# A change to a kernel

A Trainium2 kernel in raw Bass. Each change is traced through the code before it is run; then its result is given, and at the end why.

## The inputs

From the reference program:

~~~python
D_MODEL = 1024
BATCH = 1
SEQ = 1024
DEPTH = 1
CHUNK = 64
POOL_WIDTH = D_MODEL // 2
POOL_WINDOWS = (2, 4, 8, 16)
N_POOL_GROUPS = len(POOL_WINDOWS)
POOL_GROUP = POOL_WIDTH // N_POOL_GROUPS
ATTN_WIDTH = D_MODEL - POOL_WIDTH
HEAD_DIM = 64
N_HEADS = ATTN_WIDTH // HEAD_DIM
Q_BLOCK = 128
IN_WIDTH = POOL_WIDTH + 3 * ATTN_WIDTH + N_HEADS
N_EXPERTS = 32
TOP_K = 4
D_EXPERT = D_MODEL
SWIGLU_LIMIT = 7.0
SWIGLU_ALPHA = 1.702
EXPERT_BLOCK = 128
RMS_EPS = 1e-5
kernel_name = 'hybrid_pool_fox_moe_block'
_drawn_inputs = setup_inputs
def setup_inputs(seed: int = 0) -> dict:
    key = jax.random.key(seed)
    ks = jax.random.split(key, 16)
    f32 = jnp.float32
    L = DEPTH
    def nrm(k, shape, scale):
        return jax.random.normal(k, shape, f32) * scale
    return {
        'x': nrm(ks[0], (BATCH, SEQ, D_MODEL), 1.0),
        'g_mix': 1.0 + nrm(ks[1], (L, D_MODEL), 0.05),
        'w_in': nrm(ks[2], (L, D_MODEL, IN_WIDTH), D_MODEL ** -0.5),
        'b_forget': 2.0 + nrm(ks[3], (L, N_HEADS), 0.5),
        'w_pool': nrm(ks[4], (L, N_POOL_GROUPS, POOL_GROUP, POOL_GROUP), POOL_GROUP ** -0.5),
        'pool_scale': 1.0 + nrm(ks[5], (L, POOL_WIDTH), 0.1),
        'w_out': nrm(ks[6], (L, D_MODEL, D_MODEL), D_MODEL ** -0.5),
        'g_ffn': 1.0 + nrm(ks[7], (L, D_MODEL), 0.05),
        'w_router': nrm(ks[8], (L, D_MODEL, N_EXPERTS), D_MODEL ** -0.5),
        'b_router': nrm(ks[9], (L, N_EXPERTS), 0.01),
        'w_up': nrm(ks[10], (L, N_EXPERTS, D_MODEL, 2 * D_EXPERT), D_MODEL ** -0.5),
        'b_up': nrm(ks[11], (L, N_EXPERTS, 2 * D_EXPERT), 0.01),
        'w_down': nrm(ks[12], (L, N_EXPERTS, D_EXPERT, D_MODEL), D_EXPERT ** -0.5),
        'b_down': nrm(ks[13], (L, N_EXPERTS, D_MODEL), 0.01),
        'g_final': 1.0 + nrm(ks[14], (D_MODEL,), 0.05),
    }
def setup_inputs(seed=0):
    import zlib
    import numpy as np
    out = dict(_drawn_inputs(seed))
    spreads = {}
    factors = {'b_up': 8.0, 'b_down': 8.0}
    for name, (base, spread) in spreads.items():
        noise = np.random.default_rng([zlib.crc32(name.encode()), seed]).standard_normal(out[name].shape)
        drawn = base * np.exp(spread * noise) if base else spread * noise
        out[name] = __import__('jax').numpy.asarray(drawn.astype(out[name].dtype))
    for name, factor in factors.items():
        out[name] = (out[name] * factor).astype(out[name].dtype)
    return out
~~~

## The kernel

This version passes the check below. Parts that the changes do not touch are left out, as marked.

~~~python
from contextlib import ExitStack
import numpy as np
import concourse.bass as bass
from concourse import mybir
F32 = mybir.dt.float32
BF16 = mybir.dt.bfloat16
I32 = mybir.dt.int32
U32 = mybir.dt.uint32
ALU = mybir.AluOpType
ACT = mybir.ActivationFunctionType
AX = mybir.AxisListType
P = 128
D = 1024
S = 1024
KT = D // P
NT = S // P
PW = 512
NG = 4
PAD = 16
AW = 512
HD = 64
NH = AW // HD
NE = 32
TOPK = 4
# ... lines 25 to 27 left out
NEG = -1.0e30
CW = 512
NCH = 6
SLOTS = 192
# ... lines 32 to 34 left out
ROW = D + NE
class Map:
    def __init__(self, nc, at, end):
        self.nc, self.at, self.end = nc, at, end
    def take(self, name, shape, dt, at=None):
        size = 1
        for n in shape[1:]:
            size *= n
        size *= 2 if dt == BF16 else 4
        off = self.at if at is None else at
        if at is None:
            self.at += (size + 31) // 32 * 32
            assert self.at <= self.end, (name, self.at, self.end)
        return self.nc.alloc_sbuf_tensor_at(name, shape, dt, offset=off)
def build(nc, x, g_mix, w_in, b_forget, w_pool, pool_scale, w_out, g_ffn, w_router, b_router,
          w_up, b_up, w_down, b_down, g_final, ident_in, out, phases=9, dbg=None):
    ctx = ExitStack()
    with ctx:
        def sem(name):
            return ctx.enter_context(nc.semaphore(name))
        x_rows = x.rearrange("b s d -> (b s) d")
        out_rows = out.rearrange("b s d -> (b s) d")
        qk_d = nc.dram_tensor("qk_d", [2, AW, S], F32).ap()
        v_d = nc.dram_tensor("v_d", [S, AW], F32).ap()
        negc_d = nc.dram_tensor("negc_d", [NH, S], F32).ap()
        yp_d = nc.dram_tensor("yp_d", [PW, S], F32).ap()
        h2g_d = nc.dram_tensor("h2g_d", [S, ROW], F32).ap()
        acc_d = nc.dram_tensor("acc_d", [S, D], F32).ap()
        keep = Map(nc, (nc.sbuf_base + 31) // 32 * 32, nc.sbuf_usable_end)
        raw = [keep.take(f"weights{i}", [P, KT, CW], F32) for i in range(NCH)]
        ident = keep.take("ident", [P, P], F32)
        identb = keep.take("identb", [P, P], BF16)
        one = keep.take("one", [P, 1], F32)
        epsb = keep.take("eps", [P, 1], F32)
        top = keep.at
        end = nc.sbuf_usable_end // 32 * 32
        def phase():
            return Map(nc, top, end)
        ps = ctx.enter_context(nc.psum_tensor("ps", [P, 8 * 512], F32))
        psum = [ps[:, i * 512:(i + 1) * 512] for i in range(8)]
        psum2 = [ps[:, i * 1024:(i + 1) * 1024] for i in range(4)]
        s_raw = [sem(f"chunk_landed{i}") for i in range(NCH)]
        s_pd = sem("item_chunk_used")
        def cols(w, c0, n=CW):
            return w[:, c0:c0 + n].rearrange("(k p) n -> p k n", p=P)
        def item_chunk(e, c):
            w, c0 = (w_up, (0, D, CW, D + CW)[c]) if c < 4 else (w_down, (c - 4) * CW)
            return w[0, bass.ds(e, 1), :, c0:c0 + CW].rearrange("e (k p) n -> p (e k) n", p=P)
        w_in0 = w_in[0]
# ... lines 84 to 102 stand in the diff
        bfc = m.take("b_forget_col", [NH, 1], F32)
        rc = m.take("rcount", [P, PAD], F32)
        sqj = m.take("square_dump", [P, D], BF16)
        ssq = m.take("ssq", [P, NT], F32)
        rst = m.take("rstd", [P, 2 * NT], F32)
# ... lines 108 to 117 left out
        s_g = sem("proj_group")
# ... lines 119 to 125 left out
        s_rc = sem("rcount_set")
# ... lines 127 to 136 left out
        with nc.Block() as block:
            @block.sync
            def _(sp):
                sp.dma_start(xt[0][:], x_rows[0:P, :]).then_inc(s_x[0], 16)
                sp.dma_start(ident[:], ident_in).then_inc(s_c, 16)
                sp.dma_start(grow[:], g_mix.to_broadcast([P, D])).then_inc(s_c, 16)
                sp.dma_start(xt[1][:], x_rows[P:2 * P, :]).then_inc(s_x[1], 16)
                sp.dma_start(raw[0][:], pro_chunks[0]).then_inc(s_raw[0], 16)
                for i in range(2, NT):
                    sp.wait_ge(s_xn, i - 1)
                    sp.dma_start(xt[i % 2][:], x_rows[i * P:(i + 1) * P, :]).then_inc(s_x[i % 2], 16)
                sp.dma_start(wf[:], cols(w_in0, PW + 3 * AW, NH)).then_inc(s_c2, 16)
                sp.dma_start(bfc[:], b_forget.rearrange("o h -> h o"), allow_slow_non_contiguous=True).then_inc(s_c2, 16)
                sp.dma_start(psc[:], pool_scale[0].rearrange("(g p) -> p g", p=P),
                             allow_slow_non_contiguous=True).then_inc(s_c2, 16)
# ... lines 152 to 166 stand in the diff
                        dst = v_d[n * P:(n + 1) * P, :]
                    else:
                        ft, half = divmod(n - N_Q, 2)
                        dst = qk_d[ft // 4, (ft % 4) * P:(ft % 4 + 1) * P, half * 512:half * 512 + 512]
                    pool.dma_start(dst, stage[slot % 4][:]).then_inc(s_st[slot % 4], 16)
# ... lines 172 to 182 left out
            def evac(eng, n):
                eng.wait_ge(s_g, n + 1)
                if N_U <= n < N_Q:
                    g, half = divmod(n - N_U, 2)
                    if g >= 2:
                        eng.wait_ge(s_uv, POOL_DONE[g - 2])
                    dst = ubuf[g % 2][:, PAD + half * 512:PAD + half * 512 + 512]
                else:
                    slot = n if n < N_U else n - 8
                    if slot >= 4:
                        eng.wait_ge(s_st[slot % 4], 16 * (slot // 4))
                    dst = stage[slot % 4][:]
                scale = HD ** -0.5 if N_Q <= n < N_Q + 8 else 1.0
                if n % 2 == 0:
                    eng.activation(dst, psum[n % 4][:], ACT.Copy, scale=scale).then_inc(s_ge[0], 1)
                else:
                    eng.tensor_scalar(dst, psum[n % 4][:], scale, None, ALU.mult).then_inc(s_ge[1], 1)
            @block.scalar
            def _(act):
                act.wait_ge(s_eps, 2)
                def squares(i):
# ... lines 204 to 206 left out
                    act.activation(sqj[:], xt[i % 2][:], ACT.Square, accum_out=ssq[:, i:i + 1]).then_inc(s_sq, 1)
                    act.wait_ge(s_sq, 2 * i + 1)
                    act.activation(rst[:, i:i + 1], ssq[:, i:i + 1], ACT.Sqrt, bias=epsb[:],
                                   scale=1.0 / D).then_inc(s_sq, 1)
                squares(0)
                for i in range(NT):
# ... lines 213 to 215 left out
                    act.activation(hT[:, 0:4, i * P:(i + 1) * P],
                                   psum[4][:].rearrange("p (k t) -> p k t", k=4), ACT.Copy).then_inc(s_he[0], 1)
# ... lines 218 to 220 left out
                act.activation(identb[:], ident[:], ACT.Copy).then_inc(s_id, 1)
# ... lines 222 to 241 left out
            def _(dve):
# ... lines 243 to 277 left out
                for g in range(NG):
# ... lines 279 to 284 left out
                    src, w = u, 1
                    for lev in range(g + 1):
                        dst = usum[lev % 2]
# ... lines 288 to 294 left out
                        src, w = dst, 2 * w
# ... lines 296 to 313 left out
            def _(pe):
# ... lines 315 to 318 left out
                def v_group(i):
                    bank_free(i)
                    if i == 0:
                        pe.wait_ge(s_raw[0], 16)
# ... lines 323 to 327 left out
                    last.then_inc(s_g, 1)
                def pool_product(g):
# ... lines 330 to 333 left out
                    for half in range(2):
                        if g >= 1:
                            pe.wait_ge(s_pe, 2 * (g - 1) + half + 1)
                        pe.matmul(psum[6 + half][:], wp[:, g, :], p[:, PAD + half * 512:PAD + half * 512 + 512],
                                  start=True, stop=True).then_inc(s_pm, 1)
                for i in range(NT):
                    pe.wait_ge(s_xn, i + 1)
                    for b in range(2):
                        if i >= 1:
                            pe.wait_ge(s_he[b], i)
                        for j in range(4):
                            k = 4 * b + j
                            last = pe.transpose(psum[4 + b][:, j * P:(j + 1) * P], xn[i % 2][:, k * P:(k + 1) * P], ident[:])
# ... lines 347 to 351 left out
                for half in range(2):
                    for k in range(KT):
                        last = pe.matmul(psum[6 + half][0:NH, :], wf[:, k, :], hT[:, k, half * 512:half * 512 + 512],
                                         start=(k == 0), stop=(k == KT - 1))
                    last.then_inc(s_f, 1)
                for n in range(N_U, GRP):
                    c, (t, half) = 1 + (n - N_U) // 8, divmod((n - N_U) % 8, 2)
                    if t == 0 and half == 0:
                        pe.wait_ge(s_raw[c], 16)
                    bank_free(n)
                    for k in range(KT):
                        last = pe.matmul(psum[n % 4][:], raw[c][:, k, t * P:(t + 1) * P],
                                         hT[:, k, half * 512:half * 512 + 512], start=(k == 0), stop=(k == KT - 1))
                    last.then_inc(s_g, 1)
                    if half == 1 and n >= N_U + 5 and (n - N_U - 5) // 2 < NG:
                        pool_product((n - N_U - 5) // 2)
# ... lines 368 to 390 stand in the diff
        s_rr = sem("row_sum_inv_done")
        s_Pn = [sem("prob_low_normed"), sem("prob_high_normed")]
        s_T = sem("prob_transposed")
# ... lines 394 to 399 stand in the diff
                def load_head(h, s):
                    q = bass.ds(h * HD, HD)
                    sp.dma_start(QC[s][0:HD], qk_d[0, q]).then_inc(s_ld[s], 16)
# ... lines 403 to 560 stand in the diff
        brr = m.take("b_router_row", [P, NE], F32)
        bdn = m.take("b_down_sb", [NE, D], F32)
        lg = m.take("router_logits", [P, NE], F32)
        top8 = m.take("top8", [P, 8], F32)
# ... lines 565 to 567 left out
        tiny = m.take("tiny", [P, 8], F32)
        gat = m.take("gates", [P, TOPK], F32)
        ohe = m.take("one_hot", [P, TOPK, NE], F32)
        ohg = m.take("one_hot_gate", [P, TOPK, NE], F32)
        gtt = m.take("gates_t", [NE, P], F32)
# ... lines 573 to 575 left out
        s_xr = [sem(f"x_res_landed{i}") for i in range(2)]
        s_og = sem("out_proj_done")
        s_x2 = sem("x2_done")
        s_xs = sem("x2_squares")
        s_xi = sem("x2_rstd")
        s_ex = sem("gate_exp_done")
        s_rv = sem("router_dve")
        s_h2 = sem("h2_done")
        s_tt = sem("h2_transposed")
        s_te = sem("h2_t_done")
        s_rl = sem("router_product")
        s_gt = sem("gates_transposed")
# ... lines 588 to 595 stand in the diff
            def _(sp):
                sp.dma_start(ypool[:], yp_d.rearrange("(g p) t -> p g t", p=P)).then_inc(s_mc, 16)
                sp.dma_start(gfr[:], g_ffn.to_broadcast([P, D])).then_inc(s_mc, 16)
                for i in range(NT):
                    if i >= 2:
                        sp.wait_ge(s_x2, 2 * (i - 1))
                    sp.dma_start(xr[i % 2][:], x_rows[i * P:(i + 1) * P, :]).then_inc(s_xr[i % 2], 16)
                    if i == 1:
                        sp.dma_start(wr[:], w_router[0].rearrange("(k p) e -> p k e", p=P)).then_inc(s_mc, 16)
                        sp.dma_start(brr[:], b_router.to_broadcast([P, NE])).then_inc(s_mc, 16)
                        sp.dma_start(bdn[:], b_down[0]).then_inc(s_mc, 16)
                for c in range(4, NCH):
                    sp.wait_ge(s_og, 2 * NT)
                    sp.dma_start(raw[c][:], item_chunk(0, c)).then_inc(s_raw[c], 16)
            @block.gpsimd
# ... lines 611 to 668 stand in the diff
                    dve.wait_ge(s_rl, i + 1)
                    dve.tensor_tensor(lg[:], psum[6][:, 0:NE], brr[:], ALU.add).then_inc(s_rv, 1)
                    dve.wait_ge(s_rv, n + 1)
                    dve.max(top8[:], lg[:]).then_inc(s_rv, 1)
                    dve.wait_ge(s_rv, n + 2)
                    dve.tensor_scalar(tiny[:, 0:1], top8[:, 0:1], -1.0, None, ALU.mult).then_inc(s_rv, 1)
                    dve.max_index(ix8[:], top8[:], lg[:]).then_inc(s_rv, 1)
                    dve.wait_ge(s_rv, n + 4)
                    dve.tensor_copy(ixf[:], ix8[:, 0:TOPK]).then_inc(s_rv, 1)
                    dve.wait_ge(s_rv, n + 5)
                    dve.tensor_tensor(ohe[:], ioe[:].unsqueeze(1).to_broadcast([P, TOPK, NE]),
                                      ixf[:].unsqueeze(2).to_broadcast([P, TOPK, NE]), ALU.is_equal).then_inc(s_rv, 1)
                    dve.wait_ge(s_ex, i + 1)
                    dve.reciprocal(tiny[:, 2:3], tiny[:, 1:2]).then_inc(s_rv, 1)
                    dve.wait_ge(s_rv, n + 7)
                    dve.tensor_scalar(gat[:], ex[:], tiny[:, 2:3], None, ALU.mult).then_inc(s_rv, 1)
                    dve.wait_ge(s_rv, n + 8)
                    dve.tensor_tensor(ohg[:], ohe[:], gat[:].unsqueeze(2).to_broadcast([P, TOPK, NE]), ALU.mult).then_inc(s_rv, 1)
# ... lines 687 to 757 stand in the diff
        nit = m.take("item_count", [P, 1], I32)
        tok2 = m.take("token_id", [P, NT, 2], BF16)
        ios = m.take("iota_slot", [P, SLOTS], BF16)
        bup = m.take("b_up_t", [P, 2 * KT, NE], F32)
        moe_at = m.at
# ... lines 763 to 767 left out
        bul = m.take("b_up_rows", [NE, 2 * D], F32)
# ... lines 769 to 776 left out
        with nc.Block() as block:
# ... lines 778 to 781 left out
            def _(pool):
# ... lines 783 to 785 left out
                pool.affine_select(out=tri[:], in_=onb[:], pattern=[[1, P]], compare_op=ALU.is_gt, fill=0.0,
                                   base=0, channel_multiplier=-1).then_inc(s_dc, 1)
                pool.affine_select(out=trif[:], in_=onf[:], pattern=[[1, P]], compare_op=ALU.is_gt, fill=0.0,
                                   base=0, channel_multiplier=-1).then_inc(s_dc, 1)
# ... lines 790 to 819 left out
            def _(dve):
# ... lines 821 to 835 left out
                src = 1
                for q in range(2, 6):
                    dst = 3 - src
                    done(dve.scalar_tensor_tensor(out=sm[:, dst:dst + 1], in0=sm[:, 0:1], scalar=q * SLOTS + 0.5,
                                                  in1=sm[:, src:src + 1], op0=ALU.is_gt, op1=ALU.add))
                    src = dst
# ... lines 842 to 864 left out
        m.at = moe_at
# ... lines 866 to 903 left out
        with nc.Block() as block:
# ... lines 905 to 950 left out
            def x_evac(eng, i, parity):
                for r in range(parity, 4, 2):
                    eng.wait_ge(s_xt, 4 * i + r + 1)
                    dst = xg[:, 2 * r:2 * r + 2, :]
                    src = psum[4 + r][:, 0:2 * SLOTS].rearrange("p (k t) -> p k t", k=2)
# ... lines 956 to 998 left out
            def _(dve):
# ... lines 1000 to 1012 left out
                def index(i):
                    dve.wait_ge(s_ip, i + 2)
                    dve.tensor_scalar(ixs[:], psum[4][:, 0:4].rearrange("p (b a) -> p b a", a=2)[:, :, 0], float(BIGI), None,
                                      ALU.add).then_inc(s_is, 1)
                    dve.wait_ge(s_is, i + 1)
                    dve.tensor_tensor(ixn[:], ixs[:], psum[4][:, 0:4].rearrange("p (b a) -> p b a", a=2)[:, :, 1],
                                      ALU.add).then_inc(s_ix, 1)
# ... lines 1020 to 1072 left out
            def _(pe):
# ... lines 1074 to 1091 left out
                def group(i, w, c):
# ... lines 1093 to 1101 left out
                    src = xg if c < 4 else hid
# ... lines 1103 to 1198 left out
~~~

## The check

Each version is built for the chip and then run in the instruction-level simulator with its race detector on. The run must end, and the outputs must be finite and agree with the reference within bounds. A version can fail by a data race, a semaphore race, a deadlock, NaN or inf, wrong values, a read of memory that it has not written, or a refusal by the build. The simulator fills memory that was never written with NaN and refuses most reads of bytes that still belong to an earlier tile.

## Change 1, to the kernel above

~~~diff
--- before.py
+++ after.py
@@ -84,19 +84,25 @@
         w_out0 = w_out[0]
         pro_chunks = [cols(w_in0, PW + 2 * AW), cols(w_in0, 0), cols(w_in0, PW), cols(w_in0, PW + AW),
                       cols(w_out0, 0), cols(w_out0, CW)]
+        m = Map(nc, end - 4 * 4 * S - 2 * P, end)
+        QC = [m.take(f"q_rows{i}", [P, S], F32) for i in range(2)]
+        KC = [m.take(f"k_rows{i}", [P, S], F32) for i in range(2)]
+        maskb = m.take("mask", [P, P], BF16)
+        s_on = sem("attn_consts")
+        attn_end = end - 4 * 4 * S - 2 * P
         m = phase()
+        m.end = attn_end
         hT = m.take("h_t", [P, KT, S], F32)
+        x_at = m.at
         xt = [m.take(f"xt{i}", [P, D], F32) for i in range(2)]
         xn = [m.take(f"xn{i}", [P, D], F32) for i in range(2)]
+        fz, fabs, fln, negc = [m.take(f"forget_{s}", [NH, S], F32, at=x_at + 4 * D * i)
+                               for i, s in enumerate(("z", "abs", "ln", "neg_c"))]
         grow = m.take("g_mix_row", [P, D], F32)
         ubuf = [m.take(f"u{i}", [P, PAD + S], F32) for i in range(2)]
         usum = [m.take(f"u_sum{i}", [P, PAD + S], F32) for i in range(2)]
         pout = [m.take(f"pool_out{i}", [P, S], F32) for i in range(2)]
         stage = [m.take(f"stage{i}", [P, 512], F32) for i in range(4)]
-        fz = m.take("forget_z", [NH, S], F32)
-        fabs = m.take("forget_abs", [NH, S], F32)
-        fln = m.take("forget_ln", [NH, S], F32)
-        negc = m.take("neg_c", [NH, S], F32)
         wp = m.take("w_pool_sb", [P, NG, P], F32)
         wf = m.take("w_f", [P, KT, NH], F32)
         psc = m.take("pool_scale_col", [P, NG], F32)
@@ -152,15 +158,23 @@
                 sp.dma_start(wp[:], w_pool[0].rearrange("g c d -> c g d")).then_inc(s_c2, 16)
                 for n in range(1, NCH):
                     sp.dma_start(raw[n][:], pro_chunks[n]).then_inc(s_raw[n], 16)
-                for c in range(4):
-                    sp.wait_ge(s_g, NT + 8 * c)
-                    sp.dma_start(raw[c][:], item_chunk(0, c)).then_inc(s_raw[c], 16)
             @block.gpsimd
             def _(pool):
                 pool.memset(epsb[:], EPS).then_inc(s_eps, 1)
                 pool.memset(one[:], 1.0).then_inc(s_eps, 1)
                 for t in range(PAD):
                     pool.memset(rc[:, t:t + 1], 1.0 / (t + 1)).then_inc(s_rc, 1)
+                for s in range(2):
+                    pool.memset(KC[s][HD:P], 0.0).then_inc(s_on, 1)
+                    pool.wait_ge(s_on, 3 * s + 1)
+                    pool.memset(QC[s][HD:P], 0.0).then_inc(s_on, 1)
+                    pool.wait_ge(s_on, 3 * s + 2)
+                    pool.memset(QC[s][HD:HD + 1], 1.0).then_inc(s_on, 1)
+                    pool.wait_ge(s_on, 3 * s + 3)
+                pool.memset(maskb[:], 0.0).then_inc(s_on, 1)
+                pool.wait_ge(s_on, 7)
+                pool.affine_select(out=maskb[:], in_=maskb[:], pattern=[[-1, P]], compare_op=ALU.is_ge,
+                                   fill=NEG, base=0, channel_multiplier=1).then_inc(s_on, 1)
                 def store(n, slot):
                     pool.wait_ge(s_ge[n % 2], n // 2 + 1)
                     if n < N_U:
@@ -368,23 +382,22 @@
         if phases < 2:
             return
         m = phase()
-        m.end = end - 4 * S * 4
-        ya = m.take("y_attn", [P, 4, S], F32, at=m.end)
-        QC = [m.take(f"q_rows{i}", [P, S], F32) for i in range(2)]
-        KC = [m.take(f"k_rows{i}", [P, S], F32) for i in range(2)]
+        m.end = attn_end
+        ya = m.take("y_attn", [P, 4, S], F32)
+        mix_at = m.at
         VH = [m.take(f"v_head{i}", [P, NT, HD], F32) for i in range(2)]
-        pr = [m.take(f"prob{i}", [P, S], F32) for i in range(2)]
-        pt = [m.take(f"prob_t{i}", [P, NT, 2 * P], F32) for i in range(2)]
+        prb = [m.take(f"prob_big{i}", [P, S], F32) for i in range(2)]
+        prs = [m.take(f"prob_small{i}", [P, 512], F32) for i in range(2)]
+        pt = [[m.take(f"prob_t{h}{g}", [P, 2 * g + 2, 2 * P], F32) for g in range(4)] for h in range(2)]
         nmx = m.take("neg_max", [P, 16], F32)
         rsm = m.take("row_sum", [P, 16], F32)
         rrs = m.take("row_sum_inv", [P, 16], F32)
-        maskb = m.take("mask", [P, P], BF16)
         QT = 2 * NT
-        NB = [1] * 4 + [2] * 4
-        TB = 2 * sum(NB)
-        first_bank = [sum(NB[:i]) for i in range(NT)]
+        ORDER = (7, 0, 6, 1, 5, 2, 4, 3)
+        TB = 3 * NT
+        PRODUCT_AT = {4: 3, 5: 0, 8: 2, 9: 1}
+        NPROD = 8
         s_ld = [sem(f"head_landed{i}") for i in range(2)]
-        s_on = sem("attn_consts")
         s_S = sem("logits")
         s_nm = sem("neg_max_done")
         s_P = sem("exp_done")
@@ -394,6 +407,19 @@
         s_E = [sem("pt_even_done"), sem("pt_odd_done")]
         s_O = sem("attn_product")
         s_Oy = sem("y_attn_done")
+        def tile_of(n):
+            return n // NT % 2, ORDER[n % NT]
+        def prob(n):
+            return (prs if n % 2 else prb)[n // 2 % 2]
+        def logits_at(n):
+            return psum[4] if n % 2 else psum2[n // 2 % 2]
+        def banks_until(n):
+            return 3 * (n // 2) + (3 if n % 2 else 2)
+        def banks(n):
+            first, tiles = 3 * (n // 2) + 2 * (n % 2), tile_of(n)[1] + 1
+            return [(first + b, 4 * b, min(4, tiles - 4 * b)) for b in range(1 if n % 2 else 2)]
+        def product_number(h2, g):
+            return 4 * h2 + list(PRODUCT_AT.values()).index(g)
         with nc.Block() as block:
             @block.sync
             def _(sp):
@@ -403,158 +429,161 @@
                     sp.dma_start(KC[s][0:HD], qk_d[1, q]).then_inc(s_ld[s], 16)
                     sp.dma_start(KC[s][HD:HD + 1], negc_d[bass.ds(h, 1), :]).then_inc(s_ld[s], 16)
                     sp.dma_start(VH[s][:], v_d[:, q].rearrange("(k p) d -> p k d", p=P)).then_inc(s_ld[s], 16)
-                sp.wait_ge(s_on, 6)
                 load_head(0, 0)
                 load_head(1, 1)
+                for c in range(4):
+                    sp.dma_start(raw[c][:], item_chunk(0, c)).then_inc(s_raw[c], 16)
                 with sp.Fori(0, NH // 2 - 1) as j:
                     for s in range(2):
-                        sp.wait_ge(s_O, 8 * j + 2 + 4 * (s + 1))
+                        sp.wait_ge(s_O, NPROD * j + NPROD + 4 * (s + 1))
                         load_head(2 * j + 2 + s, s)
             @block.gpsimd
             def _(pool):
-                for s in range(2):
-                    pool.memset(KC[s][HD:P], 0.0).then_inc(s_on, 1)
-                    pool.wait_ge(s_on, 3 * s + 1)
-                    pool.memset(QC[s][HD:P], 0.0).then_inc(s_on, 1)
-                    pool.wait_ge(s_on, 3 * s + 2)
-                    pool.memset(QC[s][HD:HD + 1], 1.0).then_inc(s_on, 1)
-                    pool.wait_ge(s_on, 3 * s + 3)
-                pool.memset(maskb[:], 0.0).then_inc(s_on, 1)
-                pool.wait_ge(s_on, 7)
-                pool.affine_select(out=maskb[:], in_=maskb[:], pattern=[[-1, P]], compare_op=ALU.is_ge,
-                                   fill=NEG, base=0, channel_multiplier=1).then_inc(s_on, 1)
                 with pool.Fori(0, NH // 2) as j:
                     for n in range(QT):
-                        w = min(n % NT + 1, 4) * P
+                        w = min(tile_of(n)[1] + 1, 4) * P
                         pool.wait_ge(s_rr, QT * j + n + 1)
-                        pool.tensor_tensor(pr[n % 2][:, 0:w], pr[n % 2][:, 0:w], rrs[:, n:n + 1].to_broadcast([P, w]),
+                        pool.tensor_tensor(prob(n)[:, 0:w], prob(n)[:, 0:w], rrs[:, n:n + 1].to_broadcast([P, w]),
                                            ALU.mult).then_inc(s_Pn[0], 1)
-            def banks(n):
-                h2, qi = divmod(n, NT)
-                return [((TB // 2) * h2 + first_bank[qi] + b, 4 * b, min(4, qi + 1 - 4 * b)) for b in range(NB[qi])]
             def evac_pt(eng, j, n, parity):
-                g = n // 2
+                h2, qi = tile_of(n)
                 for tb, k0, blocks in banks(n):
                     if tb % 2 != parity:
                         continue
-                    eng.wait_ge(s_T, TB * j + 3 + tb + 1)
-                    eng.wait_ge(s_O, 8 * j + g + 1)
-                    dst = pt[g % 2][:, k0:k0 + blocks, (n % 2) * P:(n % 2 + 1) * P]
-                    src = psum[4 + parity][:, 0:blocks * P].rearrange("p (k t) -> p k t", t=P)
+                    eng.wait_ge(s_T, TB * j + 6 + tb + 1)
+                    eng.wait_ge(s_O, NPROD * j + product_number(h2, qi // 2) + 1)
+                    dst = pt[h2][qi // 2][:, k0:k0 + blocks, (qi % 2) * P:(qi % 2 + 1) * P]
+                    src = psum[5 + parity][:, 0:blocks * P].rearrange("p (k t) -> p k t", t=P)
                     if parity == 0:
                         eng.activation(dst, src, ACT.Copy).then_inc(s_E[0], 1)
                     else:
                         eng.tensor_copy(dst, src).then_inc(s_E[1], 1)
             @block.scalar
             def _(act):
-                act.sem_inc(s_P, 2)
+                act.sem_inc(s_P, 4)
                 act.sem_inc(s_E[0], 1)
-                act.sem_inc(s_Oy, 2)
+                act.sem_inc(s_Oy, 1)
+                def exp(j, n):
+                    w, c = (tile_of(n)[1] + 1) * P, n % QT
+                    act.wait_ge(s_nm, QT * j + n + 1)
+                    act.wait_ge(s_T, TB * j + 6 + banks_until(n - 4))
+                    act.activation(prob(n)[:, 0:w], logits_at(n)[:, 0:w], ACT.Exp, bias=nmx[:, c:c + 1],
+                                   accum_out=rsm[:, c:c + 1]).then_inc(s_P, 1)
+                def y_out(j, h2, g):
+                    o = product_number(h2, g)
+                    act.wait_ge(s_O, NPROD * j + NPROD + o + 1)
+                    r = HD * h2
+                    act.activation(ya[r:r + HD, bass.ds(j, 1), g * 2 * P:(g + 1) * 2 * P],
+                                   psum[7][0:HD, 0:2 * P].unsqueeze(1), ACT.Copy).then_inc(s_Oy, 1)
+                exp(0, 0)
                 with act.Fori(0, NH // 2) as j:
-                    def exp(n):
-                        w = (n % NT + 1) * P
-                        act.wait_ge(s_nm, QT * j + n + 1)
-                        act.wait_ge(s_T, TB * j + 3 + (first_bank[(n - 2) % NT] + NB[(n - 2) % NT]
-                                                       + (TB // 2) * ((n - 2) // NT)))
-                        act.activation(pr[n % 2][:, 0:w], psum2[n % 2][:, 0:w], ACT.Exp, bias=nmx[:, n:n + 1],
-                                       accum_out=rsm[:, n:n + 1]).then_inc(s_P, 1)
-                    def y_out(g):
-                        act.wait_ge(s_O, 8 * j + 2 + g + 1)
-                        r = HD * (g // 4)
-                        act.activation(ya[r:r + HD, bass.ds(j, 1), (g % 4) * 2 * P:(g % 4 + 1) * 2 * P],
-                                       psum[6 + g % 2][0:HD, 0:2 * P].unsqueeze(1), ACT.Copy).then_inc(s_Oy, 1)
-                    exp(0)
                     for n in range(QT):
                         if n + 1 < QT:
-                            exp(n + 1)
+                            exp(j, n + 1)
+                        else:
+                            with act.If(j + 1 < NH // 2):
+                                exp(j, QT)
                         evac_pt(act, j, n, 0)
-                        if n % 2 == 1 and n >= 3:
-                            y_out(n // 2 - 1)
-                    y_out(QT // 2 - 1)
+                        for h2 in range(2):
+                            if n - NT * h2 in PRODUCT_AT:
+                                y_out(j, h2, PRODUCT_AT[n - NT * h2])
+                    for g in (2, 1):
+                        y_out(j, 1, g)
             @block.vector
             def _(dve):
                 dve.sem_inc(s_E[1], 1)
+                def neg_max(j, n):
+                    w, c = (tile_of(n)[1] + 1) * P, n % QT
+                    dve.wait_ge(s_S, QT * j + n + 1)
+                    dve.tensor_reduce(nmx[:, c:c + 1], logits_at(n)[:, 0:w], AX.X, ALU.max,
+                                      negate=True).then_inc(s_nm, 1)
+                def norm(j, n):
+                    w, c = (tile_of(n)[1] + 1) * P, n % QT
+                    dve.wait_ge(s_P, QT * j + n + 5)
+                    dve.reciprocal(rrs[:, c:c + 1], rsm[:, c:c + 1]).then_inc(s_rr, 1)
+                    if n % 2 == 0:
+                        dve.wait_ge(s_rr, QT * j + n + 1)
+                        dve.tensor_scalar(prob(n)[:, 512:w], prob(n)[:, 512:w], rrs[:, c:c + 1], None,
+                                          ALU.mult).then_inc(s_Pn[1], 1)
+                neg_max(0, 0)
+                neg_max(0, 1)
+                norm(0, 0)
                 with dve.Fori(0, NH // 2) as j:
-                    def neg_max(n):
-                        w = (n % NT + 1) * P
-                        dve.wait_ge(s_S, QT * j + n + 1)
-                        dve.tensor_reduce(nmx[:, n:n + 1], psum2[n % 2][:, 0:w], AX.X, ALU.max,
-                                          negate=True).then_inc(s_nm, 1)
-                    def inv(n):
-                        dve.wait_ge(s_P, QT * j + n + 3)
-                        dve.reciprocal(rrs[:, n:n + 1], rsm[:, n:n + 1]).then_inc(s_rr, 1)
-                    def norm(n):
-                        w = (n % NT + 1) * P
-                        dve.wait_ge(s_rr, QT * j + n + 1)
-                        dve.tensor_scalar(pr[n % 2][:, 512:w], pr[n % 2][:, 512:w], rrs[:, n:n + 1], None,
-                                          ALU.mult).then_inc(s_Pn[1], 1)
-                    neg_max(0)
                     for n in range(QT):
-                        inv(n)
-                        if n % NT >= 4:
-                            norm(n)
-                        if n + 1 < QT:
-                            neg_max(n + 1)
+                        if n + 2 < QT:
+                            norm(j, n + 1)
+                            neg_max(j, n + 2)
+                        elif n + 2 == QT:
+                            norm(j, n + 1)
+                            with dve.If(j + 1 < NH // 2):
+                                neg_max(j, QT)
+                        else:
+                            with dve.If(j + 1 < NH // 2):
+                                norm(j, QT)
+                                neg_max(j, QT + 1)
                         evac_pt(dve, j, n, 1)
             @block.tensor
             def _(pe):
-                pe.sem_inc(s_T, 3)
-                pe.sem_inc(s_O, 2)
+                pe.sem_inc(s_T, 6)
+                pe.sem_inc(s_O, NPROD)
                 pe.wait_ge(s_on, 8)
+                def logits(j, n):
+                    h2, qi = tile_of(n)
+                    if n % NT == 0:
+                        pe.wait_ge(s_ld[h2], 64 * j + 64 * (n // QT + 1))
+                    pe.wait_ge(s_P, QT * j + n + (3 if n % 2 else 1))
+                    w, o = (qi + 1) * P, logits_at(n)
+                    for c0 in range(0, w, 512):
+                        c1 = min(c0 + 512, w)
+                        pe.matmul(o[:, c0:c1], QC[h2][:, qi * P:(qi + 1) * P], KC[h2][:, c0:c1],
+                                  start=True, stop=c1 < w)
+                    pe.matmul(o[:, w - P:w], identb[:], maskb[:], start=False, stop=True).then_inc(s_S, 1)
+                def transposes(j, n):
+                    for tb, k0, blocks in banks(n):
+                        pe.wait_ge(s_E[tb % 2], TB // 2 * j + tb // 2 + 1)
+                        if k0 == 0:
+                            pe.wait_ge(s_Pn[0], QT * j + n + 1)
+                        else:
+                            pe.wait_ge(s_Pn[1], NT * j + n // 2 + 1)
+                        for b in range(blocks):
+                            last = pe.transpose(psum[5 + tb % 2][:, b * P:(b + 1) * P],
+                                                prob(n)[:, (k0 + b) * P:(k0 + b + 1) * P], ident[:])
+                        last.then_inc(s_T, 1)
+                def product(j, h2, g):
+                    last_step = NT * h2 + max(ORDER.index(2 * g), ORDER.index(2 * g + 1))
+                    for e in range(2):
+                        pe.wait_ge(s_E[e], TB // 2 * j + 1 + (banks_until(last_step) + 1 - e) // 2)
+                    pe.wait_ge(s_Oy, NPROD * j + product_number(h2, g) + 1)
+                    last_k = 2 * g + 1
+                    for k in range(last_k + 1):
+                        c = P if k == last_k else 0
+                        last = pe.matmul(psum[7][0:HD, c:2 * P], VH[h2][:, k, :], pt[h2][g][:, k, c:2 * P],
+                                         start=(k == 0), stop=(k == last_k))
+                    last.then_inc(s_O, 1)
+                logits(0, 0)
+                logits(0, 1)
                 with pe.Fori(0, NH // 2) as j:
-                    def logits(n):
-                        h2, qi = divmod(n, NT)
-                        if qi == 0:
-                            pe.wait_ge(s_ld[h2], 64 * j + 64)
-                        pe.wait_ge(s_P, QT * j + n + 1)
-                        w = (qi + 1) * P
-                        for c0 in range(0, w, 512):
-                            c1 = min(c0 + 512, w)
-                            last = pe.matmul(psum2[n % 2][:, c0:c1], QC[h2][:, qi * P:(qi + 1) * P], KC[h2][:, c0:c1],
-                                             start=True, stop=c1 < w)
-                        last = pe.matmul(psum2[n % 2][:, w - P:w], identb[:], maskb[:], start=False, stop=True)
-                        last.then_inc(s_S, 1)
-                    def transposes(n):
-                        h2, qi = divmod(n, NT)
-                        for tb, k0, blocks in banks(n):
-                            pe.wait_ge(s_E[tb % 2], TB // 2 * j + tb // 2 + 1)
-                            if k0 == 0:
-                                pe.wait_ge(s_Pn[0], QT * j + n + 1)
-                            else:
-                                pe.wait_ge(s_Pn[1], NT * j + (4 * h2 + qi - 3))
-                            for b in range(blocks):
-                                last = pe.transpose(psum[4 + tb % 2][:, b * P:(b + 1) * P],
-                                                    pr[n % 2][:, (k0 + b) * P:(k0 + b + 1) * P], ident[:])
-                            last.then_inc(s_T, 1)
-                    def product(g):
-                        h2, gq = divmod(g, 4)
-                        tb_end = (TB // 2) * h2 + first_bank[2 * gq + 1] + NB[2 * gq + 1]
-                        for e in range(2):
-                            pe.wait_ge(s_E[e], TB // 2 * j + 1 + (tb_end + 1 - e) // 2)
-                        pe.wait_ge(s_Oy, 8 * j + g + 1)
-                        last_k = 2 * gq + 1
-                        for k in range(last_k + 1):
-                            c = P if k == last_k else 0
-                            last = pe.matmul(psum[6 + g % 2][0:HD, c:2 * P], VH[h2][:, k, :], pt[g % 2][:, k, c:2 * P],
-                                             start=(k == 0), stop=(k == last_k))
-                        last.then_inc(s_O, 1)
-                    logits(0)
                     for n in range(QT):
-                        if n + 1 < QT:
-                            logits(n + 1)
-                        transposes(n)
-                        if n % 2 == 0 and n >= 2:
-                            product(n // 2 - 1)
-                    product(QT // 2 - 1)
+                        if n + 2 < QT:
+                            logits(j, n + 2)
+                        else:
+                            with pe.If(j + 1 < NH // 2):
+                                logits(j, n + 2)
+                        transposes(j, n)
+                        for h2 in range(2):
+                            if n - NT * h2 in PRODUCT_AT:
+                                product(j, h2, PRODUCT_AT[n - NT * h2])
+                    for g in (2, 1):
+                        product(j, 1, g)
         if phases < 3:
             return
-        m = phase()
-        m.end = end - 4 * S * 4
-        msk = m.take("chosen", [P, NT, NE], BF16)
+        m = Map(nc, mix_at, end)
+        msk = m.take("chosen", [P, NT, NE], BF16, at=end - 2 * NT * NE)
+        m.end = end - 2 * NT * NE
         ypool = m.take("y_pool", [P, 4, S], F32)
         xr = [m.take(f"x_res{i}", [P, D], F32) for i in range(2)]
-        x2 = [m.take(f"x2_{i}", [P, D], F32) for i in range(3)]
-        h2r = [m.take(f"h2_row{i}", [P, ROW], F32) for i in range(3)]
+        x2 = [m.take(f"x2_{i}", [P, D], F32) for i in range(4)]
+        h2r = [m.take(f"h2_row{i}", [P, ROW], F32) for i in range(4)]
         h2t = m.take("h2_t", [P, KT, P], F32)
         gfr = m.take("g_ffn_row", [P, D], F32)
         wr = m.take("w_router_sb", [P, KT, NE], F32)
@@ -588,8 +617,8 @@
         s_gd = sem("gates_t_done")
         s_bd = sem("bias_product")
         s_ac = sem("acc_done")
-        s_hs = [sem(f"h2_stored{i}") for i in range(3)]
-        s_as = [sem(f"acc_stored{i}") for i in range(3)]
+        s_hs = [sem(f"h2_stored{i}") for i in range(4)]
+        s_as = [sem(f"acc_stored{i}") for i in range(4)]
         RV = 11
         with nc.Block() as block:
             @block.sync
@@ -611,58 +640,64 @@
             def _(pool):
                 pool.iota(ioe[:], pattern=[[1, NE]], base=0, channel_multiplier=0,
                           allow_small_or_imprecise_dtypes=True).then_inc(s_io, 1)
-                for i in range(NT):
-                    pool.wait_ge(s_rv, RV * i + RV)
-                    pool.dma_start(h2g_d[i * P:(i + 1) * P, :], h2r[i % 3][:]).then_inc(s_hs[i % 3], 16)
-                    pool.wait_ge(s_ac, 2 * i + 2)
-                    pool.dma_start(acc_d[i * P:(i + 1) * P, :], x2[i % 3][:]).then_inc(s_as[i % 3], 16)
-                for s in range(3):
-                    pool.wait_ge(s_hs[s], 16 * len(range(s, NT, 3)))
-                    pool.wait_ge(s_as[s], 16 * len(range(s, NT, 3)))
+                for i in range(NT + 2):
+                    if i < NT:
+                        pool.wait_ge(s_rv, RV * i + RV)
+                        pool.dma_start(h2g_d[i * P:(i + 1) * P, :], h2r[i % 4][:]).then_inc(s_hs[i % 4], 16)
+                    if i >= 2:
+                        t = i - 2
+                        pool.wait_ge(s_ac, 2 * t + 2)
+                        pool.dma_start(acc_d[t * P:(t + 1) * P, :], x2[t % 4][:]).then_inc(s_as[t % 4], 16)
+                for s in range(4):
+                    pool.wait_ge(s_hs[s], 16 * NT // 4)
+                    pool.wait_ge(s_as[s], 16 * NT // 4)
             @block.scalar
             def _(act):
                 def norm(i):
                     act.wait_ge(s_x2, 2 * i + 2)
-                    if i >= 3:
-                        act.wait_ge(s_hs[i % 3], 16 * (i // 3))
+                    if i >= 4:
+                        act.wait_ge(s_hs[i % 4], 16 * (i // 4))
                     if i >= 1:
                         act.wait_ge(s_xi, i)
-                    act.activation(h2r[i % 3][:, 0:D], x2[i % 3][:], ACT.Square, accum_out=tiny[:, 3:4]).then_inc(s_xs, 1)
+                    act.activation(h2r[i % 4][:, 0:D], x2[i % 4][:], ACT.Square, accum_out=tiny[:, 3:4]).then_inc(s_xs, 1)
                     act.wait_ge(s_xs, 2 * i + 1)
                     act.activation(tiny[:, 4:5], tiny[:, 3:4], ACT.Sqrt, bias=epsb[:], scale=1.0 / D).then_inc(s_xs, 1)
-                def gates(i):
+                def h2_t(i):
                     for b in range(2):
                         act.wait_ge(s_tt, 2 * i + b + 1)
                         act.activation(h2t[:, 4 * b:4 * b + 4, :], psum[4 + b][:].rearrange("p (k t) -> p k t", k=4),
                                        ACT.Copy).then_inc(s_te, 1)
+                def gates(i):
                     act.wait_ge(s_rv, RV * i + 3)
                     act.activation(ex[:], top8[:, 0:TOPK], ACT.Exp, bias=tiny[:, 0:1], accum_out=tiny[:, 1:2]).then_inc(s_ex, 1)
                 def gates_t(i):
                     act.wait_ge(s_gt, i + 1)
                     act.activation(gtt[:], psum[7][0:NE, 0:P], ACT.Copy).then_inc(s_gd, 1)
                 for i in range(NT + 2):
+                    if 1 <= i < NT + 1:
+                        h2_t(i - 1)
+                    if i >= 2:
+                        gates_t(i - 2)
                     if i < NT:
                         norm(i)
                     if 1 <= i < NT + 1:
                         gates(i - 1)
-                    if i >= 2:
-                        gates_t(i - 2)
             @block.vector
             def _(dve):
                 dve.wait_ge(s_mc, 80)
                 dve.wait_ge(s_io, 1)
+                def residual(i, half):
+                    c = slice(half * 512, (half + 1) * 512)
+                    dve.wait_ge(s_og, 2 * i + half + 1)
+                    dve.wait_ge(s_xr[i % 2], 16 * (i // 2 + 1))
+                    if i >= 4:
+                        dve.wait_ge(s_as[i % 4], 16 * (i // 4))
+                    dve.tensor_tensor(x2[i % 4][:, c], psum[2 * (i % 2) + half][:], xr[i % 2][:, c], ALU.add).then_inc(s_x2, 1)
                 def norm(i):
-                    for half in range(2):
-                        c = slice(half * 512, (half + 1) * 512)
-                        dve.wait_ge(s_og, 2 * i + half + 1)
-                        dve.wait_ge(s_xr[i % 2], 16 * (i // 2 + 1))
-                        if i >= 3:
-                            dve.wait_ge(s_as[i % 3], 16 * (i // 3))
-                        dve.tensor_tensor(x2[i % 3][:, c], psum[2 * (i % 2) + half][:], xr[i % 2][:, c], ALU.add).then_inc(s_x2, 1)
                     dve.wait_ge(s_xs, 2 * i + 2)
                     dve.reciprocal(tiny[:, 5:6], tiny[:, 4:5]).then_inc(s_xi, 1)
                     dve.wait_ge(s_xi, i + 1)
-                    dve.scalar_tensor_tensor(out=h2r[i % 3][:, 0:D], in0=x2[i % 3][:], scalar=tiny[:, 5:6], in1=gfr[:],
+                    dve.scalar_tensor_tensor(out=h2r[i % 4][:, 0:D], in0=x2[i % 4][:], scalar=tiny[:, 5:6], in1=gfr[:],
                                              op0=ALU.mult, op1=ALU.mult).then_inc(s_h2, 1)
                 def gates(i):
                     n = RV * i
@@ -687,71 +722,84 @@
                     with nc.allow_low_precision(reason="a sum of four values that are 0 or 1, one at most 1"):
                         dve.tensor_reduce(msk[:, i, :], ohe[:].rearrange("p j e -> p e j"), AX.X, ALU.add).then_inc(s_rv, 1)
                     dve.wait_ge(s_rv, n + 10)
-                    dve.tensor_reduce(h2r[i % 3][:, D:ROW], ohg[:].rearrange("p j e -> p e j"), AX.X, ALU.add).then_inc(s_rv, 1)
-                def acc(i):
-                    for half in range(2):
-                        c = slice(half * 512, (half + 1) * 512)
-                        dve.wait_ge(s_bd, 2 * i + half + 1)
-                        dve.tensor_tensor(x2[i % 3][:, c], psum[7][:], x2[i % 3][:, c], ALU.add).then_inc(s_ac, 1)
-                for i in range(NT + 2):
+                    dve.tensor_reduce(h2r[i % 4][:, D:ROW], ohg[:].rearrange("p j e -> p e j"), AX.X, ALU.add).then_inc(s_rv, 1)
+                def acc(i, half):
+                    c = slice(half * 512, (half + 1) * 512)
+                    dve.wait_ge(s_bd, 2 * i + half + 1)
+                    dve.tensor_tensor(x2[i % 4][:, c], psum[7][:], x2[i % 4][:, c], ALU.add).then_inc(s_ac, 1)
+                for i in range(NT + 3):
                     if i < NT:
+                        residual(i, 0)
+                    if i >= 3:
+                        acc(i - 3, 1)
+                    if i < NT:
+                        residual(i, 1)
                         norm(i)
                     if 1 <= i < NT + 1:
                         gates(i - 1)
-                    if i >= 2:
-                        acc(i - 2)
+                    if 2 <= i < NT + 2:
+                        acc(i - 2, 0)
             @block.tensor
             def _(pe):
                 pe.wait_ge(s_mc, 80)
-                def out_proj(i):
+                def out_proj(i, half):
                     tok = slice(i * P, (i + 1) * P)
-                    for half in range(2):
-                        if i == 0:
-                            pe.wait_ge(s_raw[4 + half], 16)
-                        if i >= 2:
-                            pe.wait_ge(s_x2, 2 * (i - 2) + half + 1)
-                        for k in range(KT):
-                            y = ypool[:, k, tok] if k < 4 else ya[:, k - 4, tok]
-                            last = pe.matmul(psum[2 * (i % 2) + half][:], y, raw[4 + half][:, k, :],
-                                             start=(k == 0), stop=(k == KT - 1))
-                        last.then_inc(s_og, 1)
-                def route(i):
+                    if i == 0:
+                        pe.wait_ge(s_raw[4 + half], 16)
+                    if i >= 2:
+                        pe.wait_ge(s_x2, 2 * (i - 2) + half + 1)
+                    for k in range(KT):
+                        y = ypool[:, k, tok] if k < 4 else ya[:, k - 4, tok]
+                        last = pe.matmul(psum[2 * (i % 2) + half][:], y, raw[4 + half][:, k, :],
+                                         start=(k == 0), stop=(k == KT - 1))
+                    last.then_inc(s_og, 1)
+                def h2_transposes(i):
                     pe.wait_ge(s_h2, i + 1)
                     for b in range(2):
                         if i >= 1:
                             pe.wait_ge(s_te, 2 * (i - 1) + b + 1)
                         for j in range(4):
                             k = 4 * b + j
-                            last = pe.transpose(psum[4 + b][:, j * P:(j + 1) * P], h2r[i % 3][:, k * P:(k + 1) * P], ident[:])
+                            last = pe.transpose(psum[4 + b][:, j * P:(j + 1) * P], h2r[i % 4][:, k * P:(k + 1) * P], ident[:])
                         last.then_inc(s_tt, 1)
+                def route(i):
                     pe.wait_ge(s_te, 2 * i + 2)
                     if i >= 1:
                         pe.wait_ge(s_rv, RV * (i - 1) + 1)
                     for k in range(KT):
                         last = pe.matmul(psum[6][:, 0:NE], h2t[:, k, :], wr[:, k, :], start=(k == 0), stop=(k == KT - 1))
                     last.then_inc(s_rl, 1)
-                def bias(i):
+                def gates_transpose(i):
                     pe.wait_ge(s_rv, RV * i + RV)
                     if i >= 1:
                         pe.wait_ge(s_ac, 2 * i)
-                    pe.transpose(psum[7][0:NE, 0:P], h2r[i % 3][:, D:ROW], ident[:]).then_inc(s_gt, 1)
-                    pe.wait_ge(s_gd, i + 1)
-                    for half in range(2):
-                        if half == 1:
-                            pe.wait_ge(s_ac, 2 * i + 1)
-                        pe.matmul(psum[7][:], gtt[:], bdn[:, half * 512:(half + 1) * 512], start=True,
-                                  stop=True).then_inc(s_bd, 1)
-                for i in range(NT + 2):
+                    pe.transpose(psum[7][0:NE, 0:P], h2r[i % 4][:, D:ROW], ident[:]).then_inc(s_gt, 1)
+                def bias(i, half):
+                    if half == 0:
+                        pe.wait_ge(s_gd, i + 1)
+                    else:
+                        pe.wait_ge(s_ac, 2 * i + 1)
+                    pe.matmul(psum[7][:], gtt[:], bdn[:, half * 512:(half + 1) * 512], start=True,
+                              stop=True).then_inc(s_bd, 1)
+                for i in range(NT + 3):
                     if i < NT:
-                        out_proj(i)
+                        out_proj(i, 0)
+                    if i >= 3:
+                        bias(i - 3, 1)
+                    if 1 <= i < NT + 1:
+                        h2_transposes(i - 1)
+                    if 2 <= i < NT + 2:
+                        gates_transpose(i - 2)
+                    if i < NT:
+                        out_proj(i, 1)
                     if 1 <= i < NT + 1:
                         route(i - 1)
-                    if i >= 2:
-                        bias(i - 2)
+                    if 2 <= i < NT + 2:
+                        bias(i - 2, 0)
         if phases < 4:
             return
         m = phase()
-        m.take("chosen_again", [P, NT, NE], BF16)
+        m.end = end - 2 * NT * NE
         posm = m.take("position", [P, NT, NE], F32)
         tab = m.take("item_table", [P, 3, ITEMS], I32)
         tbf = m.take("item_base", [P, ITEMS], F32)
~~~

### Trace

1. Hunks in order.
- H1: `QC`, `KC`, `maskb` move to the top of SBUF above `attn_end`; `s_on` is created earlier. `fz, fabs, fln, negc` are placed at `x_at + 4*D*i`, that is on `xt[0]`, `xt[1]`, `xn[0]`, `xn[1]`.
- H2: the reloads of `raw[0..3]` leave phase 1; the `s_on` memsets and the mask move into the phase 1 Pool block.
- H3: `ya` moves to the bottom; `prb`, `prs`, eight `pt` tiles; `ORDER`, `TB = 24`, `NPROD = 8`.
- H4: helpers; small logits in `psum[4]`, large in `psum2[0..1]`.
- H5: attention pipelined across the loop edge; transposes in banks 5/6, product in bank 7; initial counts `s_P` 4, `s_T` 6, `s_O` 8, `s_Oy` 1. Phase 3 map from `mix_at`, `msk` at the top, `x2`/`h2r` four deep.
- H6: four store semaphores each.
- H7, H8: phase 3 reordered on Pool, ACT, DVE and PE; phase 4 ends below `msk`.

2. Aliased forget tiles. They are first written after `s_f`. PE posts `s_f` behind all transposes of `xn`, and those waited `s_xn` up to 8, so the `xt` reads are over, and matmuls complete in order. The writers of `fz`, `fabs`, `fln`, `negc` (lines 222-241, 243-277) are left out, so their waits cannot be traced; the printed lines show no conflict.

3. Space. `keep`: 6×16384 + 512 + 256 + 64 = 99136. Reserved top: 16640. Phase 1: `hT` 32768, `xt`/`xn` 16384, `grow` 4096, `ubuf`/`usum` 16640, `pout` 8192, `stage` 8192, `sqj` 2048, `wp` 2048, small about 600: about 91000; 16384 removed, 16640 added, growth 256. Phase 2: 16384 + `VH` 4096 + `prb` 8192 + `prs` 4096 + `pt` 2×20×1024 = 40960 + 192 = 73920, smaller than phase 1. Phase 3: `ya` 16384, `ypool` 16384, `xr` 8192, `x2` 16384, `h2r` 16896, three 4096 tiles, about 3 KiB small: about 90000 without the 16640 reserve. It fits where phase 1 fits.

4. Moved constants. Nothing in phase 1 lies above `attn_end`. `s_on` reaches 8 and PE waits `s_on, 8`. The removed `sp.wait_ge(s_on, 6)` ordered the `KC[s][HD:HD+1]` load after the memset; the block boundary now does. The kernel's `phase()` reuse of addresses without printed waits points to a barrier there; the Trainium skill does not say. The `raw` reloads rest on the same boundary. `s_raw[c]` totals are unchanged.

5. Bank numbering. Even n (qi 7,6,5,4) uses two banks, odd n (qi 0..3) one. `banks(0)` = tb 0,1; `banks(1)` = tb 2; `banks(2)` = 3,4; `banks(15)` = 23. `banks_until(15)` = 24 = `TB`. Twelve evacuations per parity match `TB // 2`.

6. Logits banks. Even n reuses the bank of n−4: `s_P >= 16j+n+1` equals 4 + (n−4) + 1, so exp(n−4) has finished. Odd n reuses bank 4 of n−2: 4 + (n−2) + 1 = n+3, as written. `exp` waits `s_nm`, so DVE and ACT never read the same bank together. `s_ld`: n=0, j=0 gives 64; n=8 gives 64 on `s_ld[1]`; n=16 gives 64j+128. `logits(j,17)` follows on the same sequencer.

7. `prob` reuse. `exp(n)` waits `s_T >= 24j+6+banks_until(n−4)`. n=0: −6+2+6 = 2; n=1: 3; n=3: −3+3+6 = 6, met by the initial 6; n=4: 8, both banks of tile 0; n=16: 6+20, tile 12. Correct. `norm` waits `s_P >= n+5`, exp(n) done. Pool scales columns 0:w (w ≤ 512), DVE 512:w. `s_Pn[1]` rises once per even n; transposes wait 8j+n//2+1.

8. `rsm`, `rrs` column c is rewritten 16 tiles later. exp(n+16) waits the transposes of n+12, which waited Pool's in-order `s_Pn[0]`, which waited `s_rr`. The older readers are covered.

9. Products. PE order per trip: (0,3) at n=4, (0,0) at 5, (0,2) at 8, (0,1) at 9, (1,3) at 12, (1,0) at 13, then (1,2), (1,1): numbers 0 to 7 as `product_number` gives. (0,3): `last_step` 2, `banks_until` 5, `s_E[0] >= 1+3` (tb 0,2,4), `s_E[1] >= 1+2` (tb 1,3). (1,1): step 15, both 1+12. `s_Oy >= 8j+o+1` means y_out(o−1) finished, so bank 7 is free. y_out waits 8j+8+o+1, product o. `evac_pt` waits 8j+o+1, the same product one trip earlier. Reads of `pt[h2][g]`: the even tile writes blocks 0..2g in columns 0:128, the odd tile 0..2g+1 in 128:256; k = 2g+1 reads only c = P onward. All written.

10. Head reload. s=0 waits `s_O >= 8j+12`: products 0..3, the last of them posted after logits(7). s=1 waits 8j+16. logits(j,16) at step 14 needs `s_ld[0]`, released at step 9; `s_ld[1]` is needed at step 6 of the next trip. Each semaphore is waited at full multiples of 64, and a reload cannot start before PE passed the earlier wait.

11. Deadlock in attention. Step n: ACT exp(n+1) needs neg_max(n+1) (DVE step n−1, logits at PE step n−1). PE transposes(n) need the evacuation of tb−2 from steps n−1 or n−2 and norm(n) from DVE step n−1, which needs exp(n) from ACT step n−1. The trailing products need ACT's evacuations through step 14, which precede the trailing y_out on ACT, and (1,1) also step 15's, tb 23, on DVE. On the last trip all three engines skip tiles 16 and 17 alike. No cycle. The `If` on a loop register is new in the attention phase; nothing printed refuses it.

12. Phase 3 order. PE trip i: out_proj(i,0); bias(i−3,1) needs `s_ac >= 2(i−3)+1`, from acc(i−3,0) at DVE trip i−1; gates_transpose(i−2) needs `s_ac >= 2(i−2)`, acc(i−3,1) at DVE trip i, which of PE's trip i needs only out_proj(i,0) and bias(i−3,1). `s_ac` and `s_bd` rise in the order (0,0), (0,1), (1,0). ACT: h2_t(i−1), gates_t(i−2), norm(i) after out_proj(i,1), gates(i−1) after DVE norm(i) and route(i−1). No cycle. residual(4,0) waits the store of tile 0, which needs acc(0,1) at DVE trip 3 and `s_rv` of tile 2, also trip 3; Pool issues it at i=2.

13. Phase 3 hazards. `gtt`: gates_t(t) waits `s_gt`, posted after bias(t−1,1) in PE order. `h2t`: h2_t(t) waits `s_tt`, posted after route(t−1). Bank 7: bias(t,0) waits `s_gd`. `tiny[:,3:5]`: `s_xi >= i`. `h2r[i%4]` against gates_transpose(i−4): `s_x2` follows `s_og` of out_proj(i), later on PE. Final waits `16*NT//4` = 32 match two stores per slot. `msk` keeps its address in phase 4.

14. Weighing. No printed line yields a fault. The open points are the unseen writers of the aliased forget tiles and the build of the `If` blocks. The riskiest traced access is the single product bank 7, closed by `pe.wait_ge(s_Oy, NPROD * j + product_number(h2, g) + 1)`. The forecast is a pass.

Verdict before the run: it passes the check (chance of passing: 66 in 100).

### Result

The version failed with a data race.

~~~text
RaceCondition: Serialization hazard (Pool instruction with Q7 core 4 writing SBUF partitions 64-79 then Pool instruction with Q7 core 0 writing SBUF partitions 64-79): the earlier instruction is Pool instruction #22 and engine Pool is only synchronized with Pool instructions through #4 when the current instruction issues; two Q7 cores both reading, or both writing, the same 16 SBUF partitions at the same time can corrupt data and hang the Pool engine (seen on trn2 hardware). Make the Pool engine wait for the earlier instruction's completion before it issues the current one.
Earlier instruction:
I-140 :  PL Memset out=[dt.float32@rcount_88_set+15:[[16, 128], [1, 1]]] mode=Const constant=1031798784  update:S[rcount_set]++1
Current instruction:
I-141 :  PL Memset out=[dt.float32@k_rows0_61_set+65536:[[1024, 64], [1, 1024]]] mode=Const constant=0  update:S[attn_consts]++1
~~~

## Trying a fix

The earlier instruction, I-140, is Pool instruction #22: the last `rc[:, t:t + 1]` memset, over partitions 0-127, so Q7 core 4 writes partitions 64-79. The current one, I-141, is the first `KC[s][HD:P]` memset. It starts at partition 64, and cores are counted from there, so core 0 writes 64-79. Program order does not hold core 0 back until core 4 is done, and the Pool engine has waited only through #4. The change moved `pool.memset(KC[s][HD:P], 0.0).then_inc(s_on, 1)` directly behind the `rc` loop with no wait. A repair can make Pool wait for the sixteenth `s_rc` increment before that memset. Later shifts of start partition are already guarded: `s_on` 3 between the heads, 6 before `maskb`, 7 before `affine_select`. One wait before the loop therefore suffices.

~~~diff
--- before.py
+++ after.py
@@ -165,4 +165,5 @@
                 for t in range(PAD):
                     pool.memset(rc[:, t:t + 1], 1.0 / (t + 1)).then_inc(s_rc, 1)
+                pool.wait_ge(s_rc, PAD)
                 for s in range(2):
                     pool.memset(KC[s][HD:P], 0.0).then_inc(s_on, 1)
~~~

The loop posts exactly `PAD` = 16 increments of `s_rc`, all issued before the new wait, so it cannot block. Each core works in order, so completion of the last `rc` memset also covers the `epsb` and `one` memsets. No space or other count changes. What remains is a second fault hidden by this early stop: the left-out writers of the aliased forget tiles, the `If` blocks, or the reordered attention and router phases. Their printed counts agree on a recount. Chance of passing: 77 in 100.

The patched version passed the check.

The pass confirms that the wait on `s_rc` removes the reported hazard and that no further fault stops the check; the patched version was not run on a chip. It is a cure, not a silencing: the two writes of the same partitions are now ordered. Given up is only the overlap of the cores between the last `rc` memset and the first `KC` memset. Every moved line stays, and no other printed place needs mending. Of the three later waits named before the run, only the one for `s_on` 6 stands at a shift of start partition, from 64 to 0: both heads' memsets start at partition 64, and `maskb` and `affine_select` both start at 0.

## Why change 1 failed

The deciding rule is the message's: two Q7 cores writing the same 16 partitions at once can corrupt data and hang Pool, even where the bytes differ. The Trainium skill, GPSIMD Engine Reference, says that consecutive Pool instructions are no barrier between cores. In the earlier kernel the `KC` memset opened the attention Pool block, likely protected by the block boundary. The message reports harm seen on trn2; no chip run is shown.

The trace in hindsight. Step 4 went wrong by omission: "Moved constants. Nothing in phase 1 lies above `attn_end`. `s_on` reaches 8 and PE waits `s_on, 8`." The step checked the addresses and the consumers of the moved memsets, never their new predecessor on Pool. The moved block waits after every memset, but nothing waits before its first one. The `rc` memsets run back to back without waits and pass, since they all start at partition 0 and write different columns; for this hazard the wait matters where the start partition changes. Step 14's "No printed line yields a fault" is therefore false.

The counts of steps 5, 9 and 10, on which the attention phase rests, hold, and the patched version passes with them unchanged. The trace named no fault at all.

To carry over. When Pool instructions are moved behind other Pool instructions, compare the partition ranges of the moved ones with those of every earlier Pool compute instruction whose completion Pool has not yet waited for, and do the same for the instructions that now follow them; if two ranges overlap but start at different partitions, look for a completion wait between them even when the tensors differ.
